# A change to a kernel

A Trainium2 kernel in raw Bass. Each change is traced through the code before it is run; then its result is given, and at the end why.

## The inputs

From the reference program:

~~~python
D_MODEL = 1024
BATCH = 1
SEQ = 1024
DEPTH = 2
QBLOCK = 128
WINDOW = 128
EPS = 1e-6
ROPE_THETA = 10000.0
MLA_HEADS = D_MODEL // 128
MLA_Q_RANK = D_MODEL // 4
MLA_KV_RANK = D_MODEL // 8
MLA_NOPE = 64
MLA_ROPE = 32
MLA_V = 64
SWA_HEADS = D_MODEL // 128
SWA_KV_HEADS = SWA_HEADS // 4
SWA_HEAD_DIM = 64
FOX_HEADS = D_MODEL // 64
FOX_HEAD_DIM = 64
FOX_WIDTH = FOX_HEADS * FOX_HEAD_DIM
FORGET_BIAS_INIT = 2.0
EVEN_WIDTH = MLA_HEADS * MLA_V + SWA_HEADS * SWA_HEAD_DIM
EVEN_SPLITS = (MLA_Q_RANK, MLA_KV_RANK, MLA_ROPE, SWA_HEADS * SWA_HEAD_DIM,
               SWA_KV_HEADS * SWA_HEAD_DIM, SWA_KV_HEADS * SWA_HEAD_DIM, EVEN_WIDTH)
ODD_SPLITS = (FOX_WIDTH, FOX_WIDTH, FOX_WIDTH, FOX_HEADS, FOX_WIDTH)
N_EVEN = (DEPTH + 1) // 2
N_ODD = DEPTH // 2
DEPTH_2 = 1
MIX_WIDTH = D_MODEL
MLSTM_WIDTH = D_MODEL // 2
MLSTM_HEADS = 4
MLSTM_HEAD_DIM = MLSTM_WIDTH // MLSTM_HEADS
CHUNK = 64
CONV_WIDTH = 4
POOL_WIDTH = MIX_WIDTH - MLSTM_WIDTH
MEM_LEN = 256
def setup_inputs(seed=0):
    out = dict(first_inputs(seed))
    for name, value in second_inputs(seed + 1).items():
        if name != "x":
            out[name + "_2"] = value
    return out
def setup_inputs(seed=0):
    import zlib
    import numpy as np
    out = dict(_drawn_inputs(seed))
    spreads = {}
    factors = {'e_g_in': 3.056,
     'e_g_q_a': 8.0,
     'e_g_kv_a': 8.0,
     'e_sinks': 36.514,
     'b_i_2': 64.0,
     'head_norm_g_2': 4.912,
     'router_bias_2': 2.912,
     'ln_moe_b_2': 2.853,
     'o_g_in': 8.0,
     'o_b_f': 5.364,
     'pool_scale_2': 3.677}
    for name, (base, spread) in spreads.items():
        noise = np.random.default_rng([zlib.crc32(name.encode()), seed]).standard_normal(out[name].shape)
        drawn = base * np.exp(spread * noise) if base else spread * noise
        out[name] = __import__('jax').numpy.asarray(drawn.astype(out[name].dtype))
    for name, factor in factors.items():
        out[name] = (out[name] * factor).astype(out[name].dtype)
    return out
~~~

## The kernel

This version passes the check below. Parts that the changes do not touch are left out, as marked.

~~~python
from contextlib import ExitStack
import concourse.bass as bass
from concourse import mybir
F32 = mybir.dt.float32
BF16 = mybir.dt.bfloat16
I32 = mybir.dt.int32
U32 = mybir.dt.uint32
ALU = mybir.AluOpType
ACT = mybir.ActivationFunctionType
AXX = mybir.AxisListType.X
MUL, ADD, SUB, MAX, MIN = ALU.mult, ALU.add, ALU.subtract, ALU.max, ALU.min
S = 1024
D = 1024
NT = 8
NK = 8
# ... lines 16 to 42 left out
KW = 256
class Event:
    def __init__(self, sem, base=0):
        self.sem, self.base, self.n = sem, base, 0
# ... lines 47 to 50 left out
    def again(self, n=0):
        at = self.block(n)
        return Event(self.sem, self.base + at)
# ... lines 54 to 60 left out
    def wait_ge(self, event, value):
        if value > self.seen.get(id(event), 0):
            self.eng.wait_ge(event.sem, event.base + value)
            self.seen[id(event)] = value
class Chain:
    def __init__(self, eng, sem):
        self.eng, self.sem, self.n = eng, sem, 0
# ... lines 68 to 70 left out
    def done(self):
        self.eng.wait_ge(self.sem, self.n)
def program(nc, x, positions, e_g_in, e_w_in, e_g_q_a, e_w_q_up, e_g_kv_a, e_w_kv_up, e_sinks, e_w_out,
# ... lines 74 to 78 left out
    with ctx:
        def event(name):
            return Event(ctx.enter_context(nc.semaphore(name)))
        vec, act, pe, pool, sync = nc.vector, nc.scalar, nc.tensor, nc.gpsimd, nc.sync
        A = ctx.enter_context(nc.sbuf_tensor("arena", [128, 52920], F32))
        PS = ctx.enter_context(nc.psum_tensor("banks", [128, 4096], F32))
# ... lines 85 to 101 left out
        HT = area(32 * KW).rearrange("p (k s) -> p k s", k=8)
        OT = area(32 * KW).rearrange("p (k s) -> p k s", k=8)
        WR = [area(16 * KW) for _ in range(4)]
        X0 = top[0]
# ... lines 106 to 111 left out
        def scr(kb, words):
            return SCR[:, int(kb * KW):int(kb * KW) + words]
        def bank(b, n=1):
            return PS[:, 512 * b:512 * (b + n)]
        def cols(buf, t):
            return buf[:, :, 128 * t:128 * t + 128]
        def tiled(buf, k):
            return buf.rearrange("p (k c) -> p k c", k=k)
# ... lines 120 to 125 left out
        def mm(o, a, b, start, stop):
            return pe.matmul(o, a, b, start=start, stop=stop)
# ... lines 128 to 135 left out
        def landed(eng, name):
            eng.wait_ge(*w_at[name])
# ... lines 138 to 159 left out
        wq = [tiled(weights(f"cross {j}", turns[j], 1), 8) for j in range(2)]
# ... lines 161 to 164 left out
        V = Waits(vec)
        C = Waits(act)
        P = Waits(pe)
        G = Waits(pool)
        Y = Waits(sync)
        vs = Chain(vec, c_v.sem)
        cs = Chain(act, c_a.sem)
        gs = Chain(pool, event("pool_step").sem)
# ... lines 173 to 185 left out
        def meet(eng, stage):
            for e, n in stage:
                eng.wait_ge(e, n)
# ... lines 189 to 209 left out
        lat_proj, lat_sq, lat_eps, lat_root = event("latents_projected"), event("latents_squared"), event("latents_variance"), event("latents_root")
        lat_normed, lat_turned, lat_out = event("latents_normed"), event("latents_turned"), event("latents_out")
# ... lines 212 to 397 left out
        def pool_entry():
# ... lines 399 to 401 left out
            for i in range(NT + 2):
# ... lines 403 to 406 left out
                if i >= 2:
                    s = an2[(i - 2) % 3]
                    G.wait_ge(lat_eps, i - 1)
                    root(s[:, 4:6], s[:, 2:4]).then_inc(lat_root.sem, 1)
# ... lines 411 to 448 left out
        def act_queries():
            meet(C, entry_over)
            for i in range(NT + 1):
                if i < NT:
# ... lines 453 to 457 left out
                    act.activation(VM[:, i, :], gb, ACT.Copy, scale=0.5).then_inc(v_out.sem, 1)
                if i >= 1:
                    t = i - 1
                    C.wait_ge(q_turned, 2 * t + 1)
                    act.activation(QT8[0:96, 0:4, 128 * t:128 * t + 128], tiled(bank(4)[0:96, :], 4),
                                   ACT.Copy).then_inc(qt_a.sem, 1)
# ... lines 464 to 490 left out
        f_pe, f_a, gate_done = event("filler_projected"), event("filler_out"), event("gate_ready")
        class Pairs:
# ... lines 493 to 512 left out
            def emptied(self, eng, key):
                k = self.turn[key]
                if k % 2:
                    eng.wait_ge(pt_a, self.a + k // 2 + 1)
                else:
                    eng.wait_ge(pt_v, self.v + k // 2 + 1)
# ... lines 519 to 574 left out
        def act_pairs(st, exponentials, filler):
            for s in range(st.n + 1):
                if s < st.n:
                    exponentials(s)
                if s >= 1:
                    for dst, src in turned_out(st, C, s - 1, 0):
                        act.activation(dst, src, ACT.Copy).then_inc(pt_a.sem, 1)
                filler(s)
                if s >= 1:
                    for dst, src in turned_out(st, C, s - 1, 1):
                        act.activation(dst, src, ACT.Copy).then_inc(pt_a.sem, 1)
                    if s % 4 == 0 and st.by_act(("o", s // 4 - 1)):
                        st.turned(C, ("o", s // 4 - 1))
                        C.wait_ge(og_done, st.og + s // 4 - 1)
                        act.activation(st.GRT, bank(5), ACT.Copy).then_inc(pt_a.sem, 1)
        def dve_pairs(st, largest, gate, gate_ready, filler):
            for s in range(st.n + 2):
# ... lines 592 to 605 left out
                if s >= 2 and (s - 2) % 4 == 3:
# ... lines 607 to 609 left out
                    vec.tensor_tensor(OT[:, g // 2, 512 * (g % 2):512 * (g % 2) + 512], bank(6), st.GRT, MUL).then_inc(og_done.sem, 1)
# ... lines 611 to 621 left out
        def act_gate(src, u, free):
            C.wait_ge(gate_done, free)
            act.activation(GE[u % 2][:, 0:128], src, ACT.Tanh, scale=0.5).then_inc(f_a.sem, 1)
        def dve_gate(dst, src, u, f):
            V.wait_ge(f_a, f)
# ... lines 627 to 641 left out
        def pe_mla_unit(q, u):
# ... lines 643 to 650 left out
            m.then_inc(f_pe.sem, 1)
        def pe_mla_first(u):
            P.wait_ge(f_a, mla.fa + u - 3)
            P.wait_ge(gate_done, mla.g + mla_gates(u - 3))
            pe_mla_unit(0, u)
        def pe_mla_filler(s):
# ... lines 657 to 659 left out
            for u in MLA_STEPS[s % 8]:
                if MLA_UNITS[u][0] == "k":
                    P.wait_ge(f_a, mla.fa + 10 * q + u)
                    P.wait_ge(og_done, mla.og + 2 * (q - 1))
                else:
                    P.wait_ge(f_a, mla.fa + 10 * q + (u - 1 if u in (3, 5) else u))
                    P.wait_ge(gate_done, mla.g + 8 * q + mla_gates(u))
                pe_mla_unit(q, u)
        def act_mla_unit(q, u):
            C.wait_ge(f_pe, mla.f + 10 * q + u + 1)
            zb = mla_bank(q, u)
            kind, n = MLA_UNITS[u]
            if kind == "k":
# ... lines 673 to 675 left out
                m.then_inc(f_a.sem, 1)
# ... lines 677 to 690 left out
        def pe_mla_scores(s):
            p, t = s // 8, s % 8
            n = 128 * (t + 1)
            P.wait_ge(f_a, mla.fa + 10 * p + 5)
# ... lines 695 to 702 left out
        def pe_mla():
# ... lines 704 to 706 left out
            P.wait_ge(f_a, mla.fa + 9)
# ... lines 708 to 761 left out
        def pe_swa_unit(unit, b, free):
            P.wait_ge(f_a, swa_fa + free)
            P.wait_ge(gate_done, swa_g + swa_gates(free))
# ... lines 765 to 779 left out
            m.then_inc(f_pe.sem, 1)
        def act_swa_unit(unit, b):
            kind, q, j = unit
            C.wait_ge(f_pe, swa_f + SWA_UNITS.index(unit) + 1)
            if kind == "k":
# ... lines 785 to 788 left out
                m.then_inc(f_a.sem, 1)
            elif kind == "v":
                act.activation(VS[:, j, :], bank(b)[:, 0:128], ACT.Copy, scale=0.5).then_inc(f_a.sem, 1)
            elif kind == "q":
                C.wait_ge(ws_done, 8 * (q - 1))
                act.activation(QS[q % 2][:, 512 * j:512 * j + 512], bank(b), ACT.Copy, scale=0.125).then_inc(f_a.sem, 1)
# ... lines 795 to 809 left out
        def pe_swa():
# ... lines 811 to 814 left out
            for s in range(32 + 3):
                if s < 32:
# ... lines 817 to 821 left out
                    P.wait_ge(f_a, swa_fa + swa_queries(p))
# ... lines 823 to 862 left out
        def act_swa():
# ... lines 864 to 866 left out
            for s in range(32 + 3):
# ... lines 868 to 877 left out
                if 1 <= s <= 32:
# ... lines 879 to 883 left out
                    act.activation(tiled(PW[i % 8], 2)[:, :, lo:256], tiled(bank(4 + k % 2), 2)[:, :, lo:256],
                                   ACT.Copy).then_inc(sw_out.sem, 1)
                for unit in swa_steps(s)[1:]:
                    act_swa_unit(unit, swa_bank(unit))
                if s >= 6 and s % 4 == 2:
# ... lines 889 to 892 left out
                    act.activation(GRTS, bank(4 + k % 2), ACT.Copy).then_inc(sw_out.sem, 1)
# ... lines 894 to 938 left out
        def sp_window():
            wi = e_w_in[0]
            Y.wait_ge(f_pe, swa_f)
# ... lines 942 to 946 left out
            Y.wait_ge(f_pe, swa_f + swa_queries(3))
# ... lines 948 to 962 left out
        def act_turned(st, t):
            C.wait_ge(x_turned, st.turn + 2 * t + 1)
            act.activation(HT[:, 0:4, 128 * t:128 * t + 128], tiled(bank(4), 4), ACT.Copy).then_inc(ht_a.sem, 1)
        def dve_turned(st, t):
            V.wait_ge(x_turned, st.turn + 2 * t + 2)
            vec.tensor_copy(HT[:, 4:8, 128 * t:128 * t + 128], tiled(bank(5), 4)).then_inc(ht_v.sem, 1)
# ... lines 969 to 1006 left out
            def bank(self, p, i):
                return bank((7 * (p - self.first) + i) % 4)
        def pe_pair(st, p, i):
            n = p - st.first
            e = st.lefts[n % 2]
            left, right = ((st.rows(2 * p, 0), st.weight(0, 0)), (st.rows(2 * p, 1), st.weight(1, 0)), (e[1], st.right[1]),
                           (e[0], st.right[0]), (e[2], st.weight(1, 1)), (st.rows(2 * p + 1, 0), st.weight(0, 1)),
                           (st.rows(2 * p + 1, 1), st.right[2]))[i]
            if 7 * n + i >= 4:
                n4, i4 = divmod(7 * n + i - 4, 7)
                if i4 == 0:
                    P.wait_ge(st.p1_done, n4 + 1)
                elif i4 in (4, 6):
                    P.wait_ge(res_done, st.res + 2 * (n4 + st.first) + i4 // 2 - 1)
                else:
                    P.wait_ge(st.passed, 5 * n4 + i4)
            if i == 2:
                P.wait_ge(st.right_v, 2)
                P.wait_ge(st.left, n + 1)
# ... lines 1026 to 1031 left out
            m.then_inc(st.made.sem, 1)
# ... lines 1033 to 1037 left out
        def pe_out_pairs(st, names, before, more=None, ahead=None):
# ... lines 1039 to 1063 left out
        def act_pair_first(st, p):
            n = p - st.first
            C.wait_ge(st.made, 7 * n + 1)
            C.wait_ge(st.passed, 5 * n - 3)
            C.wait_ge(st.added, 4 * n - 3)
            act.activation(st.p1, st.bank(p, 0), ACT.Copy).then_inc(st.p1_done.sem, 1)
        def act_pairs_rms(st, before, stored, made=0):
# ... lines 1071 to 1082 left out
        def act_pair_scale(st, t, xb):
            x_landed(C, xb, t)
            act.activation(XB[t % 3], XB[t % 3], ACT.Copy, scale=ALPHA).then_inc(st.scaled.sem, 1)
        def act_pairs_ln(st, before, xb, ahead=None):
# ... lines 1087 to 1098 left out
        def dve_pair_right(st):
            vec.tensor_tensor(st.right[0], st.weight(0, 1), st.weight(0, 0), SUB).then_inc(st.right_v.sem, 1)
            V.wait_ge(st.right_v, 1)
            vec.tensor_tensor(st.right[1], st.weight(1, 1), st.right[0], SUB).then_inc(st.right_v.sem, 1)
        def dve_pair(st, p, i):
            n = p - st.first
            a, b, zb = XB[2 * p % 3], XB[(2 * p + 1) % 3], st.bank(p, i)
            V.wait_ge(st.made, 7 * n + i + 1)
# ... lines 1107 to 1127 left out
        def dve_pairs_rms(st, names, before, xb, gains, made=0):
# ... lines 1129 to 1152 left out
        def pool_left_pair(st, p):
            n = p - st.first
            e = st.lefts[n % 2]
            a11, a12, a21, a22 = st.rows(2 * p, 0), st.rows(2 * p, 1), st.rows(2 * p + 1, 0), st.rows(2 * p + 1, 1)
            G.wait_ge(st.made, 7 * n - 7)
# ... lines 1158 to 1162 left out
            pool.tensor_tensor(e[2], a12, e[1], SUB).then_inc(st.left.sem, 1)
        def pool_pairs(st, names, before, xb, root_of):
# ... lines 1165 to 1168 left out
            G.wait_ge(st.right_v, 1)
            for p in range(st.first, 4):
                n = p - st.first
                a, b = XB[2 * p % 3], XB[(2 * p + 1) % 3]
                if n == 0:
                    for t in range(1, 2 * st.first):
                        root_of(st, t)
                    G.wait_ge(proj_done, st.proj + 2 * st.first)
                    pool.tensor_tensor(st.weight(0, 1), st.weight(1, 1), st.weight(0, 1), SUB).then_inc(st.right_p.sem, 1)
                for t in (2 * p, 2 * p + 1):
                    if st.scaled is None:
                        x_landed(G, xb, t)
                    else:
                        G.wait_ge(st.scaled, t + 1)
                    if t == 2 * p:
                        G.wait_ge(st.p1_done, n + 1)
                        pool.tensor_tensor(a[:, 0:512], a[:, 0:512], st.p1, ADD).then_inc(st.added.sem, 1)
                        if n == 0:
                            G.wait_ge(st.right_v, 2)
                            pool.tensor_tensor(st.right[2], st.weight(1, 0), st.right[1], SUB).then_inc(st.right_p.sem, 1)
                G.wait_ge(st.passed, 5 * n + 2)
                pool.tensor_tensor(b[:, 0:512], b[:, 0:512], st.u2, ADD).then_inc(st.added.sem, 1)
                G.wait_ge(st.passed, 5 * n + 3)
# ... lines 1192 to 1197 left out
        def pool_rms_root(st, i):
            s = ent[i % 3]
            G.wait_ge(eps_done, st.eps + i + 1)
            root(s[:, 2:3], s[:, 1:2]).then_inc(pow_done.sem, 1)
        def pool_ln_root(st, i):
            s = lnst[i % 3]
            G.wait_ge(eps_done, st.eps + i + 1)
# ... lines 1205 to 1235 left out
        RIGHT = [tiled(WR[3][:, 0:2048], 4), tiled(WR[3][:, 2048:4096], 4), tiled(A[:, X0:X0 + 2048], 4)]
# ... lines 1237 to 1374 left out
        def act_fox_unit(unit):
# ... lines 1376 to 1378 left out
            act.activation((QF, KF)[j][0][:, 512 * n:512 * n + 512], fox_bank(unit), ACT.Copy,
                           scale=(0.125, 1.0)[j]).then_inc(ring_a.sem, 1)
        def pe_quad(n, j, part=0, parts=1):
# ... lines 1382 to 1384 left out
            left, right = ((w[0][0], right_part(0, 0)), (e[1], RIGHT[1]), (w[0][1], right_part(1, 0)), (e[0], RIGHT[0]),
# ... lines 1386 to 1411 left out
        def act_quad_first(n):
            c11, f = quad_places(n)[0], quad_places(n)[4]
# ... lines 1414 to 1416 left out
            act.activation(c11, bank(6 + 7 * n % 2), ACT.Copy, scale=f).then_inc(quad_a.sem, 1)
        def act_gate_tanh(q):
            for n in range(2):
                C.wait_ge(quad_v, 14 * q + (7, 5)[n])
                C.wait_ge(gates_done, 2 * q - 1 + n)
                act.activation(GX[n], OT[:, q, 512 * n:512 * n + 512], ACT.Tanh, scale=0.5).then_inc(tanh_done.sem, 1)
        def dve_quad(n, j):
            c11, c12, c21, c22, f = quad_places(n)
            zb = bank(6 + (7 * n + j) % 2)
            V.wait_ge(quad_made, 7 * n + j + 1)
            if j == 1:
                V.wait_ge(quad_a, n + 1)
                vec.scalar_tensor_tensor(c21, zb, f, c11, MUL, ADD).then_inc(quad_v.sem, 1)
            elif j == 2:
                vec.scalar_tensor_tensor(c11, zb, f, c11, MUL, ADD).then_inc(quad_v.sem, 1)
            elif j == 3:
                V.wait_ge(quad_v, 7 * n + 1)
                vec.scalar_tensor_tensor(c12, zb, f, c21, MUL, ADD).then_inc(quad_v.sem, 1)
            elif j == 4:
                V.wait_ge(quad_v, 7 * n + 3)
                vec.scalar_tensor_tensor(c21, c21, 1.0 / f, zb, MUL, ADD).then_inc(quad_v.sem, 1)
                vec.scalar_tensor_tensor(c22, c12, 1.0 / f, zb, MUL, ADD).then_inc(quad_v.sem, 1)
            elif j == 5:
                vec.scalar_tensor_tensor(c12, zb, f, c12, MUL, ADD).then_inc(quad_v.sem, 1)
            else:
                V.wait_ge(quad_v, 7 * n + 4)
                vec.tensor_tensor(c21, c21, zb, ADD).then_inc(quad_v.sem, 1)
        def pool_left(n):
# ... lines 1445 to 1447 left out
            if n >= 2:
                G.wait_ge(quad_made, 7 * n - 7)
# ... lines 1450 to 1454 left out
            pool.tensor_tensor(e[2], w[0][1], e[1], SUB).then_inc(left_made.sem, 1)
        def pool_right():
            b11, b12, b21, b22 = right_part(0, 0), right_part(0, 1), right_part(1, 0), right_part(1, 1)
            pool.tensor_tensor(RIGHT[0], b12, b11, SUB).then_inc(right_made.sem, 1)
            G.wait_ge(right_made, 1)
            pool.tensor_tensor(RIGHT[1], b22, RIGHT[0], SUB).then_inc(right_made.sem, 1)
            stored_all(G)
            G.wait_ge(right_made, 2)
            pool.tensor_tensor(RIGHT[2], b21, RIGHT[1], SUB).then_inc(right_made.sem, 1)
            G.wait_ge(ff_proj, 2)
            fox_made(G, ("k", 0, 1))
            pool.tensor_tensor(b12, b22, b12, SUB).then_inc(right_made.sem, 1)
# ... lines 1467 to 1592 left out
        def act_fox():
# ... lines 1594 to 1601 left out
            for u in range(FOX_STEPS):
# ... lines 1603 to 1605 left out
                if u % 2:
                    C.wait_ge(vt_turned, u)
                    C.wait_ge(st_pv, u - 1)
                    act.activation(VF[:, 0:4, :], tiled(bank(4), 4), ACT.Copy).then_inc(vt_a.sem, 1)
                    C.wait_ge(vt_turned, u + 1)
                    act.activation(VF[:, 4:8, :], tiled(bank(5), 4), ACT.Copy).then_inc(vt_a.sem, 1)
# ... lines 1612 to 1743 left out
        def pool_fox():
# ... lines 1745 to 1747 left out
            for u in range(FOX_STEPS):
# ... lines 1749 to 1751 left out
                for h in range(2):
                    for i, (b, n, lo) in enumerate(fox_chunks(u)):
                        G.wait_ge(st_exp, fox_chunks_before(u, h) + i + 1)
# ... lines 1755 to 1788 left out
        class Units:
# ... lines 1790 to 1797 left out
            def bank(self, key):
                return bank(6 + self.of[key][0] % 2)
            def free(self, key):
                i = self.of[key][0]
                if i >= 2:
                    self.emptied(P, self.order[i - 2][0])
                return self.bank(key)
            def emptied(self, eng, key):
                _, by, n = self.of[key]
                if by == "a":
                    eng.wait_ge(f_a, self.a + n + 1)
                else:
                    eng.wait_ge(f_v, self.v + n + 1)
            def made(self, eng, key):
                eng.wait_ge(f_pe, self.p + self.of[key][0] + 1)
# ... lines 1813 to 1831 left out
        PSC = stats(4)
# ... lines 1833 to 1853 left out
        order = [(("ig", 0), "v"), (("ig", 1), "v")] + mix_order(0) + [("so", "v"), (("wb", 0, 0), "v"), (("wb", 0, 1), "v")]
# ... lines 1855 to 1901 left out
        def pe_mix_qk(h, w, n):
# ... lines 1903 to 1906 left out
            m.then_inc(f_pe.sem, 1)
        def pe_mix_vo(h, t):
# ... lines 1909 to 1911 left out
            m.then_inc(f_pe.sem, 1)
        def pe_mix_wb(h):
            P.wait_ge(gate_step, 7)
            for n in range(2):
                mm(mix.free(("wb", h, n)), SEL[0:4, 128 * h:128 * h + 128], T1[0:4, 512 * n:512 * n + 512], True,
                   True).then_inc(f_pe.sem, 1)
# ... lines 1918 to 1937 left out
        def act_mix_tanh(h, w):
            C.wait_ge(conv_done, 2 * h + w + 1)
            C.wait_ge(silu_done, 2 * h + w)
            act.activation(EX, CV[h % 2][w], ACT.Tanh, scale=0.5).then_inc(conv_exp.sem, 1)
        def act_mix_qk(h, w, n):
# ... lines 1943 to 1945 left out
            act.activation(zb[:, 3 + 512 * n:515 + 512 * n], mix.bank(("qk"[w], h, n)), ACT.Copy).then_inc(f_a.sem, 1)
        def act_mix_vo(h, t):
# ... lines 1948 to 1952 left out
            act.activation(VO[h % 2][:, t, 130:258], zb[:, 128:256], ACT.Tanh, scale=0.5).then_inc(f_a.sem, 1)
# ... lines 1954 to 2008 left out
        def pe_mix_gates(n):
# ... lines 2010 to 2012 left out
            m.then_inc(f_pe.sem, 1)
# ... lines 2014 to 2018 left out
        def pe_mix_gates_2():
# ... lines 2020 to 2025 left out
            mm(mix.free("so")[:, 0:32], ones_r[:, 0:128], SO4[0:4, :], True, True).then_inc(f_pe.sem, 1)
# ... lines 2027 to 2147 left out
        def act_mixer():
# ... lines 2149 to 2164 left out
            for s in range(32 + 3):
# ... lines 2166 to 2169 left out
                if s >= 3:
# ... lines 2171 to 2173 left out
                    act.activation(OT[:, h, 128 * t:128 * t + 128], bank(4)[:, 0:128], ACT.Copy).then_inc(hn_out.sem, 1)
# ... lines 2175 to 2211 left out
        def dve_chunk_out(i):
# ... lines 2213 to 2215 left out
            vs(vec.tensor_scalar(num[:, 0:128], num[:, 0:128], s[:, 8:9], s[:, 11:12], SUB, MUL))
# ... lines 2217 to 2219 left out
            mix.emptied(V, ("vo", h, t))
            vs.done()
            vec.scalar_tensor_tensor(HN[i % 4], VO[h % 2][:, t, 130:258], 1.0, num[:, 0:128], ADD, MUL).then_inc(hn_done.sem, 1)
        def dve_mixer():
# ... lines 2224 to 2234 left out
            mix.emptied(V, ("wb", 0, 1))
            dve_decay(0)
            for s in range(32 + 3):
                if s < 31:
                    mix.emptied(V, ("wb", (s + 1) // 8, 1))
# ... lines 2240 to 2253 left out
        def pool_mixer():
            for i in range(32):
                s = NUM[i % 5][:, 136:152]
                G.wait_ge(ch_eps, i + 1)
# ... lines 2258 to 2260 left out
        def pe_pools(s):
            for piece in POOLS.get(s, ()):
                g = piece[1]
                if piece[0] == "u":
                    n = piece[2]
                    landed(P, "pools")
                    ub = mix.free(piece)
                    for k in range(NK):
                        m = mm(ub, w_pin[:, k, 128 * g:128 * g + 128], HT[:, k, 512 * n:512 * n + 512], k == 0, k == 7)
                    m.then_inc(f_pe.sem, 1)
                else:
                    landed(P, "pool mix")
                    P.wait_ge(pool_in, 4 - g)
                    for n in range(2):
                        mm(mix.free(("pm", g, n)), w_pmix[:, g, :], UM[g % 2][:, 512 * n:512 * n + 512], True,
                           True).then_inc(f_pe.sem, 1)
        def act_pools(s):
            for piece in POOLS.get(s, ()):
                if piece[0] == "u":
# ... lines 2280 to 2284 left out
                    mix.made(C, piece)
                    act.activation(UP[1 - g % 2][:, 512 * n:512 * n + 512], mix.bank(piece), ACT.Copy).then_inc(f_a.sem, 1)
                else:
                    g = piece[1]
                    C.wait_ge(z_done, 24)
                    for n in range(2):
                        mix.made(C, ("pm", g, n))
                        act.activation(OT[:, 4 + g, 512 * n:512 * n + 512], mix.bank(("pm", g, n)), ACT.Identity,
                                       scale=PSC[:, g:g + 1]).then_inc(f_a.sem, 1)
        def dve_pools(s):
            for piece in POOLS.get(s - 1, ()):
                g = piece[1]
                if piece[0] == "u" and piece[2] == 1:
                    u, cur, sh = UP[1 - g % 2], UP[1 - g % 2], 1
                    win = 2 ** (g + 1)
                    mix.emptied(V, ("u", g, 1))
# ... lines 2301 to 2309 left out
                    if g < 2:
                        mix.made(V, ("pm", g + 2, 1))
                    vec.tensor_tensor(UM[g % 2][:, 0:16], cur[:, 0:16], u[:, 0:16], SUB)
                    vec.scalar_tensor_tensor(UM[g % 2][:, 16:1024], cur[:, 16:1024], 1.0 / win, u[:, 16:1024], MUL,
                                             SUB).then_inc(pool_in.sem, 1)
# ... lines 2315 to 2332 left out
        def dve_layer_norm(st, t, gains, stored, per):
# ... lines 2334 to 2339 left out
            vs(vec.tensor_scalar(xn, buf, s[:, 12:13], s[:, 15:16], SUB, MUL))
# ... lines 2341 to 2344 left out
        def dve_pairs_ln(st, names, before, gains, stored, per=16):
            meet(V, before)
            for name in names:
                landed(V, name)
# ... lines 2349 to 2375 left out
        x3_stored = over(*d_sn)
        out3_over = over(res_done, xn_done, ht_a, ht_v, x_turned) + out3.over
        def sp_out3():
            meet(Y, mix_over)
# ... lines 2380 to 2396 left out
        ent8 = [stats(12) for _ in range(3)]
        d_mem = d_aug[2].again()
        xs_done, xm_done, xe_done = event("cross_scores"), event("cross_max"), event("cross_exponentials")
        mem_turned, mem_a = event("memory_turned"), event("memory_out_by_act")
        mem_turned.block(4)
        mem_a.block(4)
        px_turned, px_a, px_v = mem_turned.again(), mem_a.again(), event("cross_out_by_dve")
        xv_done, xo_done = event("cross_values"), event("cross_scaled")
# ... lines 2405 to 2417 stand in the diff
            load_k(wx[3], w_xkv_2[0][:, 1536:2048], d_w[1])
            xu.made(Y, ("k", 0, 3))
            load_k(wq[0], w_xq_2[0][:, 0:512], d_w[0])
            xu.made(Y, ("k", 1, 3))
            load_k(wq[1], w_xq_2[0][:, 512:1024], d_w[2])
            xu.made(Y, ("v", 0, 1))
            load_k(w_o4[0], w_xo_2[0][:, 0:512], d_w[3])
            xu.made(Y, ("v", 1, 1))
            load_k(w_o4[1], w_xo_2[0][:, 512:1024], d_w[1])
        def pe_cross_keys(j, c):
            landed(P, f"memory {j}")
            kb = xu.free(("k", j, c))
            for k in range(NK):
                m = mm(kb[:, 0:256], wx[j][:, k, 128 * c:128 * c + 128], MT[:, k, :], k == 0, k == 7)
            m.then_inc(f_pe.sem, 1)
# ... lines 2433 to 2442 left out
        def pe_cross():
            meet(P, out3_over)
            for j in range(2):
                for c in range(4):
                    if (j, c) > (0, 1):
                        pe_cross_keys(j, c)
            for j in range(2):
                landed(P, f"memory {2 + j}")
                for t in range(2):
                    vb = xu.free(("v", j, t))
                    for k in range(NK):
# ... lines 2454 to 2467 stand in the diff
                    P.wait_ge(xe_done, s - 1)
                    sc = bank(2 * (s % 2), 2)
                    for h in range(4):
                        for k in range(2):
                            m = mm(sc[:, 256 * h:256 * h + 256], OT[:, 2 * h + k, 128 * s:128 * s + 128], KX[:, 2 * h + k, :],
                                   k == 0, k == 1)
                    m.then_inc(xs_done.sem, 1)
                for c in CROSS_VALUES.get(s, ())[:2]:
                    pe_cross_values(*c)
# ... lines 2477 to 2486 left out
        def pe_cross_values(g, c):
# ... lines 2488 to 2492 left out
            for k in range(2):
                m = mm(bank(6 + n % 2), VX[:, k, 128 * c:128 * c + 128], HT[:, 2 * (c // 2) + k, 512 * g:512 * g + 512],
                       k == 0, k == 1)
            m.then_inc(xv_done.sem, 1)
        def act_cross_values(g, c):
            if c % 2 == 0:
                C.wait_ge(xv_done, 8 * g + c + 1)
                act.activation(OT[:, c, 512 * g:512 * g + 512], bank(6), ACT.Copy).then_inc(ox_a.sem, 1)
        def dve_cross_values(g, c):
            if c % 2:
                V.wait_ge(xv_done, 8 * g + c + 1)
                vec.tensor_copy(OT[:, c, 512 * g:512 * g + 512], bank(7)).then_inc(ox_v.sem, 1)
        def act_cross_ahead():
            for t in range(2):
                for half in range(2):
                    C.wait_ge(mem_turned, 2 * t + half + 1)
                    act.activation(MT[:, 4 * half:4 * half + 4, 128 * t:128 * t + 128], tiled(bank(4 + half), 4),
                                   ACT.Copy).then_inc(mem_a.sem, 1)
        def act_cross():
            meet(C, out3_over)
            for j in range(2):
# ... lines 2514 to 2525 stand in the diff
                if 1 <= s <= NT:
                    t = s - 1
                    C.wait_ge(px_turned, 2 * t + 1)
                    act.activation(HT[:, 0:4, 128 * t:128 * t + 128], tiled(bank(4), 4), ACT.Copy).then_inc(px_a.sem, 1)
                if s < NT:
                    C.wait_ge(xm_done, s + 1)
                    C.wait_ge(px_turned, 2 * s - 2)
                    sc, e = bank(2 * (s % 2), 2), ent8[s % 3]
# ... lines 2534 to 2536 left out
                    m.then_inc(xe_done.sem, 1)
                for c in CROSS_VALUES.get(s, ())[2:]:
                    act_cross_values(*c)
        def dve_cross():
            meet(V, out3_over)
            for d, n in x3_stored:
                V.wait_ge(d, n)
            for j in range(2):
# ... lines 2545 to 2550 stand in the diff
                    vec.tensor_reduce(ent8[s % 3][:, 0:4], tiled(bank(2 * (s % 2), 2), 4), AXX, MAX,
                                      negate=True).then_inc(xm_done.sem, 1)
                for c in CROSS_VALUES.get(s, ())[:2]:
                    dve_cross_values(*c)
                if 1 <= s <= NT:
                    t = s - 1
                    V.wait_ge(px_turned, 2 * t + 2)
                    vec.tensor_copy(HT[:, 4:8, 128 * t:128 * t + 128], tiled(bank(5), 4)).then_inc(px_v.sem, 1)
# ... lines 2559 to 2579 left out
        IO = scr(0.5625, 128)
        d_r = d_aug[3].again()
        WD = [scr(24, 2048), scr(32, 2048)]
        d_d = [d.again() for d in d_aug[0:2]]
        def load_expert(e):
            buf = wgu[e]
            load_k(buf[:, :, 0:256], w_gate_2[0][ORDER[e]], d_w[turns[e % 4]])
            load_k(buf[:, :, 256:512], w_up_2[0][ORDER[e]], d_w[turns[e % 4]])
# ... lines 2588 to 2594 stand in the diff
            for d, n in x3_stored:
                Y.wait_ge(d, n)
            load(GN_L, row(ln_x_g_2[0]), d_g)
            load(BN_L, row(ln_x_b_2[0]), d_g)
            for t in range(3):
                load_tile(x3, t, out4)
            load(RW, router_w_2.rearrange("(k p) c -> p k c", p=128), d_r)
            load(RBs, row(router_bias_2), d_r)
            load(IO, cst[:, C_N:C_N + 128], d_r)
            def first_down():
                Y.wait_ge(out4.made, 28)
# ... lines 2606 to 2610 left out
        def pe_route(t):
            P.wait_ge(d_r, 48)
            for k in range(NK):
                m = mm(bank(6)[:, 16 * t:16 * t + 16], HT[:, k, 128 * t:128 * t + 128], RW[:, k, :], k == 0, k == 7)
# ... lines 2615 to 2630 left out
        TOK, GSL = rt(8), rt(32)
# ... lines 2632 to 2637 left out
        def act_route():
            C.wait_ge(r_done, NT)
            act.activation(SCO, bank(6)[:, 0:128], ACT.Exp, scale=-1.0).then_inc(r_exp.sem, 1)
# ... lines 2641 to 2654 left out
        def dve_route():
# ... lines 2656 to 2744 left out
            vs(vec.tensor_scalar(COL, COL, MAGIC, None, SUB))
# ... lines 2746 to 2791 left out
        OTf = [OT[:, k, :] for k in range(8)]
        XG = OTf[0:4]
        XT = [tiled(A[:, 12288 + 2048 * i:12288 + 2048 * i + 8 * NS], 8) for i in range(2)]
# ... lines 2795 to 2806 left out
        def gather(j):
            c = block_of(j)
            G.wait_ge(xg_turned, 2 * (j - 3))
# ... lines 2810 to 2812 left out
        def pool_moe():
            for d, n in x4_stored:
                G.wait_ge(d, n)
            meet(G, out4_over)
            G.wait_ge(r_index, 2)
            for j in range(4):
                gather(j)
            for y in range(8):
                for j in range(3 * y + 4, min(3 * y + 7, 24)):
                    gather(j)
                for i in range(3 * y, 3 * y + 3):
                    c = column(i)
                    G.wait_ge(ys_a, i + 1)
                    G.wait_ge(ys_v, i + 1)
                    G.wait_ge(d_put, 48 * y)
# ... lines 2828 to 2830 left out
        def sp_moe():
            meet(Y, out4_over)
# ... lines 2833 to 2870 left out
        def pe_moe():
# ... lines 2872 to 2876 left out
            for x in range(17):
                y = x // 2
                if x < 16:
# ... lines 2880 to 2883 left out
                    for m_ in range(4):
                        gb = bank(m_ // 2)[:, NS * (m_ % 2):NS * (m_ % 2) + NS]
                        for k in range(NK):
# ... lines 2887 to 2910 left out
        def act_moe_turned(j):
            C.wait_ge(xg_turned, 2 * j + 1)
            moe_turned(C, lambda dst, src: act.activation(dst, src, ACT.Copy), j, 0, bank(4), xt_a)
# ... lines 2914 to 2919 left out
        def act_moe():
            meet(C, out4_over)
# ... lines 2922 to 2924 left out
            for x in range(17):
                if x < 16:
                    C.wait_ge(gu_half, x + 1)
                    C.wait_ge(ht_done, x - 1)
                    act.activation(GEX[x % 2], bank(0)[:, 0:2 * NS], ACT.Tanh, scale=0.5).then_inc(ge_exp.sem, 1)
                for j in moe_turns(x)[:1]:
                    act_moe_turned(j)
                for i in moe_downs(x):
# ... lines 2933 to 2936 left out
                    act.activation(YS[i % 3][:, 0:512], bank((2, 6)[i % 2]), ACT.Identity,
                                   scale=GSL[:, c:c + 1]).then_inc(ys_a.sem, 1)
# ... lines 2939 to 2943 left out
        def dve_moe():
            meet(V, out4_over)
# ... lines 2946 to 2966 left out
        fb_w = [d.again() for d in d_w[0:2]]
        for d_, n_ in ((xg_turned, 48), (xt_a, 24), (ht_done, 16), (dn_done, 24), (ge_exp, 16)):
            d_.block(n_)
        fb_z, fb_h, fb_t, fb_tc, fb_y, fb_add, fb_x = (
            e.again() for e in (proj_done, ht_done, xg_turned, xt_a, dn_done, res_done, ge_exp))
# ... lines 2972 to 2976 left out
        def sp_all():
# ... lines 2978 to 2981 left out
            load(OT, x4.rearrange("(t p) c -> p t c", p=128), fb_x4)
# ... lines 2983 to 2989 left out
            for t in range(NT):
                sync.dma_start(x5[128 * t:128 * t + 128, :], OT[:, t, :]).then_inc(fb_st.sem, 16)
        def pe_all():
            for e in range(16):
                wb, wd = tiled(WR[e % 2], 8), tiled(WD[e % 2], 2)
                P.wait_ge(fb_w[e % 2], 48 * (e // 2 + 1))
                for t in range(NT):
# ... lines 2997 to 3001 left out
                    for k in range(NK):
                        m = mm(bank(6 + i % 2), HT[:, k, 128 * t:128 * t + 128], wb[:, k, :], k == 0, k == 7)
# ... lines 3004 to 3017 left out
        def act_all():
            for i in range(128):
                C.wait_ge(fb_z, i + 1)
                C.wait_ge(fb_t, i - 1)
                act.activation(HS[i % 2][:, 256:512], bank(6 + i % 2)[:, 0:256], ACT.Exp, scale=-1.0).then_inc(fb_x.sem, 1)
                C.wait_ge(fb_t, i + 1)
                C.wait_ge(fb_y, i - 1)
                act.activation(HF[i % 2], bank(4 + i % 2)[:, 0:256], ACT.Copy).then_inc(fb_tc.sem, 1)
        def dve_all():
            V.wait_ge(d_put, 384)
            V.wait_ge(fb_x4, 16)
            for i in range(128):
# ... lines 3030 to 3041 left out
                vec.tensor_tensor(OT[:, t, :], OT[:, t, :], bank(2 * (i % 2), 2), ADD).then_inc(fb_add.sem, 1)
# ... lines 3043 to 3061 left out
        def pool_last():
            for t in range(NT):
                s = lnst[t % 3]
                G.wait_ge(eps_done, fin.eps + t + 1)
                root(s[:, 15:16], s[:, 14:15]).then_inc(pow_done.sem, 1)
        def act_last():
            for t in range(NT):
                s = lnst[t % 3]
                C.wait_ge(mean_scaled, t + 1)
                act.activation(OTf[t], OTf[t], ACT.Identity, scale=s[:, 15:16], bias=s[:, 16:17]).then_inc(last_norm.sem, 1)
# ... lines 3072 to 3099 left out
        def pe_program():
# ... lines 3101 to 3110 left out
            pe_out_pairs(out4, ("out 4a", "out 4b"), cross_over, pe_route)
            pe_route_slots()
            pe_moe()
        def act_program():
# ... lines 3115 to 3124 left out
            act_pairs_ln(out4, cross_over, x_out4)
            act_route()
            act_moe()
        def dve_program():
# ... lines 3129 to 3138 left out
            dve_pairs_ln(out4, ("out 4a", "out 4b"), cross_over, g_out4 + 32, s_out4, 32)
            dve_route()
            dve_moe()
        def pool_program():
            pool_entry()
            pool_pairs(out1, ("out 1a", "out 1b"), swa_over, x_out1, pool_rms_root)
            pool_fox()
            pool_rms_root(out2, 0)
# ... lines 3147 to 3152 stand in the diff
        pe_program()
        act_program()
        dve_program()
        pool_program()
        for eng in (V, C, P, G, Y):
            eng.wait_ge(flag_done, 1)
            eng.before_branch()
        more = nc.values_load(FLG[0:1, 0:1], min_val=0, max_val=1)
        with nc.If(more == 1):
# ... lines 3162 to 3165 left out
            for eng in (V, C, P, G, Y):
                all_end(eng)
        for eng in (V, C, P, G, Y):
# ... lines 3169 to 3216 left out
~~~

## The check

Each version is built for the chip and then run in the instruction-level simulator with its race detector on. The run must end, and the outputs must be finite and agree with the reference within bounds. A version can fail by a data race, a semaphore race, a deadlock, NaN or inf, wrong values, a read of memory that it has not written, or a refusal by the build. The simulator fills memory that was never written with NaN and refuses most reads of bytes that still belong to an earlier tile.

## Change 1, to the kernel above

~~~diff
--- before.py
+++ after.py
@@ -2405,13 +2405,90 @@
         ox_a, ox_v = event("cross_rows_out_by_act"), event("cross_rows_out_by_dve")
         order = [(("k", j, c), "a") for j in range(2) for c in range(4)]
         order += [(("v", j, t), "v") for j in range(2) for t in range(2)]
-        order += [(("q", j, c, n), "a") for j in range(2) for c in range(4) for n in range(2)]
         xu = Units(order)
         for e in (xs_done, xm_done, xe_done, px_a, px_v, ox_a, ox_v, xo_done):
             e.block(NT)
         for e in (px_turned, xv_done):
             e.block(2 * NT)
         cross_over = over(ox_a, ox_v, px_a, px_v, xo_done, xv_done, px_turned)
+        XR = [tiled(scr(40, 2048), 4), tiled(scr(48, 2048), 4), tiled(A[:, X0:X0 + 2048], 4)]
+        XL = [[tiled(scr(2 * i, 512), 4) for i in range(3)], [tiled(scr(k, 512), 4) for k in (6, 56, 58)]]
+        qx_made, qx_first, qx_passed = lat_proj.again(28), lat_sq.again(4), lat_eps.again(28)
+        qx_left, qx_right = lat_root.again(4), lat_normed.again(4)
+        cross_over += [(qx_made, 28), (qx_first, 4), (qx_passed, 28)]
+        def cross_rows(k, n):
+            return HT[:, 4 * k:4 * k + 4, 512 * n:512 * n + 512]
+        def cross_columns(n, r, k):
+            c = 2 * (n % 2) + r
+            return wq[n // 2][:, 4 * k:4 * k + 4, 128 * c:128 * c + 128]
+        def cross_places(n):
+            c = 4 * (n // 2) + 2 * (n % 2)
+            return OT[:, c, 0:512], OT[:, c, 512:1024], OT[:, c + 1, 0:512], OT[:, c + 1, 512:1024]
+        def pe_cross_quad(n):
+            landed(P, f"cross {n // 2}")
+            e = XL[n % 2]
+            for i in range(7):
+                left, right = ((cross_columns(n, 0, 0), cross_rows(0, 0)), (cross_columns(n, 0, 1), cross_rows(1, 0)), (e[1], XR[1]),
+                               (e[0], XR[0]), (e[2], cross_rows(1, 1)), (cross_columns(n, 1, 0), cross_rows(0, 1)),
+                               (cross_columns(n, 1, 1), XR[2]))[i]
+                if 7 * n + i >= 4:
+                    n4, i4 = divmod(7 * n + i - 4, 7)
+                    if i4 == 0:
+                        P.wait_ge(qx_first, n4 + 1)
+                    else:
+                        P.wait_ge(qx_passed, 7 * n4 + (2, 1, 3, 4, 6, 7)[i4 - 1])
+                if i == 2:
+                    P.wait_ge(qx_right, 2)
+                    P.wait_ge(qx_left, n + 1)
+                elif i == 5:
+                    P.wait_ge(qx_right, 4)
+                for k in range(4):
+                    m = mm(bank((7 * n + i) % 4), left[:, k, :], right[:, k, :], k == 0, k == 3)
+                m.then_inc(qx_made.sem, 1)
+        def act_cross_quad(n):
+            C.wait_ge(qx_made, 7 * n + 1)
+            act.activation(cross_places(n)[0], bank(7 * n % 4), ACT.Copy, scale=1.0 / 16.0).then_inc(qx_first.sem, 1)
+        def dve_cross_quad(n):
+            c11, c12, c21, c22 = cross_places(n)
+            f, b = 1.0 / 16.0, [bank((7 * n + i) % 4) for i in range(7)]
+            V.wait_ge(qx_made, 7 * n + 2)
+            V.wait_ge(qx_first, n + 1)
+            V.wait_ge(qx_made, 7 * n + 3)
+            vec.scalar_tensor_tensor(c21, b[2], f, c11, MUL, ADD).then_inc(qx_passed.sem, 1)
+            vec.scalar_tensor_tensor(c11, b[1], f, c11, MUL, ADD).then_inc(qx_passed.sem, 1)
+            V.wait_ge(qx_made, 7 * n + 4)
+            V.wait_ge(qx_passed, 7 * n + 1)
+            vec.scalar_tensor_tensor(c22, b[3], f, c21, MUL, ADD).then_inc(qx_passed.sem, 1)
+            V.wait_ge(qx_made, 7 * n + 5)
+            V.wait_ge(qx_passed, 7 * n + 3)
+            vec.scalar_tensor_tensor(c12, b[4], f, c22, MUL, ADD).then_inc(qx_passed.sem, 1)
+            V.wait_ge(qx_made, 7 * n + 6)
+            vec.scalar_tensor_tensor(c22, b[5], f, c22, MUL, ADD).then_inc(qx_passed.sem, 1)
+            vec.scalar_tensor_tensor(c21, b[5], f, c21, MUL, ADD).then_inc(qx_passed.sem, 1)
+            V.wait_ge(qx_made, 7 * n + 7)
+            V.wait_ge(qx_passed, 7 * n + 6)
+            vec.scalar_tensor_tensor(c21, b[6], f, c21, MUL, ADD).then_inc(qx_passed.sem, 1)
+        def pool_cross():
+            meet(G, out3_over)
+            for d, n in x3_stored:
+                G.wait_ge(d, n)
+            pool.tensor_tensor(XR[0], cross_rows(0, 1), cross_rows(0, 0), SUB).then_inc(qx_right.sem, 1)
+            G.wait_ge(qx_right, 1)
+            pool.tensor_tensor(XR[1], cross_rows(1, 1), XR[0], SUB).then_inc(qx_right.sem, 1)
+            G.wait_ge(qx_right, 2)
+            pool.tensor_tensor(XR[2], cross_rows(1, 0), XR[1], SUB).then_inc(qx_right.sem, 1)
+            pool.tensor_tensor(cross_rows(0, 1), cross_rows(1, 1), cross_rows(0, 1), SUB).then_inc(qx_right.sem, 1)
+            for n in range(4):
+                landed(G, f"cross {n // 2}")
+                G.wait_ge(qx_made, 7 * n - 7)
+                a11, a12, a21, a22 = [cross_columns(n, r, k) for r in range(2) for k in range(2)]
+                e = XL[n % 2]
+                gs(pool.tensor_tensor(e[0], a21, a22, ADD))
+                gs.done()
+                gs(pool.tensor_tensor(e[1], e[0], a11, SUB))
+                gs(pool.tensor_tensor(a21, a11, a21, SUB))
+                gs.done()
+                pool.tensor_tensor(e[2], a12, e[1], SUB).then_inc(qx_left.sem, 1)
         def sp_cross():
             meet(Y, out3_over)
             load_k(wx[2], w_xkv_2[0][:, 1024:1536], d_w[3])
@@ -2454,14 +2531,9 @@
                         m = mm(vb, MT[:, k, 128 * t:128 * t + 128], wx[2 + j][:, k, :], k == 0, k == 7)
                     m.then_inc(f_pe.sem, 1)
             for j in range(2):
-                landed(P, f"cross {j}")
-                for c in range(4):
-                    for n in range(2):
-                        qb = xu.free(("q", j, c, n))
-                        for k in range(NK):
-                            m = mm(qb, wq[j][:, k, 128 * c:128 * c + 128], HT[:, k, 512 * n:512 * n + 512], k == 0, k == 7)
-                        m.then_inc(f_pe.sem, 1)
-            xu.emptied(P, ("q", 1, 3, 1))
+                pe_cross_quad(2 * j)
+                pe_cross_quad(2 * j + 1)
+            P.wait_ge(qx_passed, 28)
             xu.emptied(P, ("v", 1, 1))
             for s in range(NT + 2):
                 if s < NT:
@@ -2514,12 +2586,8 @@
                 for c in range(4):
                     xu.made(C, ("k", j, c))
                     act.activation(KX[:, 4 * j + c, :], xu.bank(("k", j, c))[:, 0:256], ACT.Copy).then_inc(f_a.sem, 1)
-            for j in range(2):
-                for c in range(4):
-                    for n in range(2):
-                        xu.made(C, ("q", j, c, n))
-                        act.activation(OT[:, 4 * j + c, 512 * n:512 * n + 512], xu.bank(("q", j, c, n)), ACT.Copy,
-                                       scale=1.0 / 16.0).then_inc(f_a.sem, 1)
+            for n in range(4):
+                act_cross_quad(n)
             for s in range(NT + 2):
                 for c in CROSS_VALUES.get(s, ())[:2]:
                     act_cross_values(*c)
@@ -2545,6 +2613,8 @@
                 for t in range(2):
                     xu.made(V, ("v", j, t))
                     vec.tensor_copy(VX[:, t, 512 * j:512 * j + 512], xu.bank(("v", j, t))).then_inc(f_v.sem, 1)
+            for n in range(4):
+                dve_cross_quad(n)
             for s in range(NT + 2):
                 if s < NT:
                     V.wait_ge(xs_done, s + 1)
@@ -2588,7 +2658,7 @@
         def load_down(e):
             load_k(tiled(WD[e % 2], 2), w_down_2[0][ORDER[e]], d_d[e % 2])
         def sp_out4():
-            xu.made(Y, ("q", 1, 3, 1))
+            Y.wait_ge(qx_made, 28)
             load_expert(0)
             load_expert(1)
             meet(Y, cross_over)
@@ -3147,6 +3217,7 @@
             pool_pairs(out2, out2_names, fox_over, x_out2, pool_rms_root)
             pool_mixer()
             pool_pairs(out3, ("out 3a", "out 3b"), mix_over, x_out3, pool_ln_root)
+            pool_cross()
             pool_pairs(out4, ("out 4a", "out 4b"), cross_over, x_out4, pool_ln_root)
             pool_moe()
         sp_program()
~~~

### Trace

1. The diff, in order.
- Unit list: the sixteen `("q", …)` keys leave `order`, so `xu` holds 8 `k` and 4 `v` keys.
- New buffers: `XR` (scratch 40–48 and 48–56 KB, and 2048 words at `X0`) and `XL` (scratch 0–8 and 56–60 KB).
- New events `qx_*` come from `lat_*.again(..)`, and `cross_over` gains three entries.
- New PE, ACT, DVE and Pool functions compute the queries with seven half-size products per `n`, in banks 0–3.
- `pe_cross`, `act_cross` and `dve_cross` call them; `sp_out4` waits on `qx_made` 28; `pool_program` gains `pool_cross()`.

2. Algebra. Let B11, B12, B21, B22 be `cross_rows(0,0)`, `(0,1)`, `(1,0)`, `(1,1)`, and let A be the weight columns by (r, k).
- Pool right side: XR0 = B12−B11, XR1 = B22−XR0, XR2 = B21−XR1, and B12 becomes B22−B12.
- Pool left side: e0 = A21+A22, e1 = e0−A11, A21 becomes A11−A21, e2 = A12−e1.
- The products are P0 = A11·B11, P1 = A12·B21, P2 = e1·XR1, P3 = e0·XR0, P4 = e2·B22, P5 = (A11−A21)(B22−B12), P6 = A22·XR2.
- DVE forms c21 = P0+P2, c11 = P0+P1, c22 = c21+P3, c12 = c22+P4, c22 += P5, c21 += P5, c21 += P6.
- This is Winograd's form: C12 = P0+P2+P3+P4, C22 = P0+P2+P3+P5, C21 = P0+P2+P5+P6. Every term carries 1/16 once. The signs hold.

3. Output places. For n = 0, 1, 2, 3, `c` in `cross_places` is 0, 2, 4, 6. For n = 3, `cross_columns` takes `wq[1]` columns 256–383 and 384–511, which are output chunks 6 and 7. The removed code wrote `OT[:, 4 * j + c, …]`, the same chunks. Shapes are [128,4,128] by [128,4,512] into 512 words, one bank.

4. Bank reuse. DVE's increments within a quad release b2, b1, b3, b4, then b5 by two reads, then b6. Is `(2, 1, 3, 4, 6, 7)[i4 - 1]` the right count for each? For i4 = 1 it is 2 (b1), for 2 it is 1, for 5 it is 6 (both reads), for 6 it is 7. Index 4 waits `qx_first` 1, since product 0 is read by ACT alone. Index 10 (n=1, i=3) reuses bank 2 from index 6 and waits 7. Index 27 reuses bank 3 from index 23 = (3,2) and waits 22, the first release of quad 3. PE, ACT and DVE never hold one bank together.

5. Circular waits? DVE's first pass in quad 0 needs `qx_made` 3; indices 0–2 need no release, only `qx_right` 2 and `qx_left` 1 from Pool. Index 5 needs passed 2, available after made 3 and first 1. Index 7 needs passed 3, hence made 4. In quad 1, DVE's pass 8 needs made 10, that is index 9, which needs passed 6, hence made 6. Pool's n = 2 waits made 7 and n = 3 waits 14; PE then waits `qx_left` 3 at index 16. `wq[1]` is loaded after `xu.made(Y, ("k", 1, 3))`, before the quads on PE. No cycle.

6. DVE dependencies. The Trainium skill, VectorE page, says the pipeline drain does not make a same-engine read-after-write safe. Reading c21 into c22 waits passed 7n+1; c12 from c22 waits 7n+3; c22 += b5 is behind that wait; c21 += b6 waits 7n+6. ACT's c11 is covered by `qx_first` n+1. The overwrite of c11 after its read in the preceding instruction is a write after a read with no wait between the two. Each read after a write has a closing line.

7. Pool dependencies. The GPSIMD page says consecutive instructions are no barrier between cores; here each elementwise core reads its own partitions, and waits are present anyway. XR1 waits `qx_right` 1, XR2 and the in-place B12 wait 2, so XR0 has finished reading old B12. Overwriting a21 follows `gs.done()` after e0 read it; e2 follows a second `gs.done()`. PE uses changed a21 at i = 5 after `qx_left` n+1, and changed B12 after `qx_right` 4. No product reads old B12 or old A21. Reuse of `XL[0]` at n = 2 waits made 7, past quad 0's last product. All operands lie in SBUF, which GPSIMD may touch.

8. Neighbouring users of those bytes. ACT and DVE write HT from `px_turned`, which PE signals after the quads; PE had waited `qx_right` 4, so Pool's HT reads are done too. `load_expert` waits `qx_made` 28, which implies all Pool work on `wq` through `qx_left` 4. Scores take banks 0–3 after `P.wait_ge(qx_passed, 28)`, which covers ACT's reads through `qx_first`. Removing the wait on `("q", 1, 3, 1)` leaves banks 6 and 7 guarded by `xu.emptied(P, ("v", 1, 1))`, with v(1,0) emptied earlier by the same DVE.

9. New scratch. Pool writes only after `out3_over` and `x3_stored`, so earlier tenants of out3 and the stored tiles are gone. IO at 0.5625 KB and the x3 tiles are loaded after `meet(Y, cross_over)`. Could `KX`, `VX` or `MT` overlap `XR` or `XL`? Their placing lines are left out. `WD` at 24–40 KB stays clear.

10. Semaphore bases. Does `lat_proj.again(28)` start above the entry's increments? `again` takes `at = self.block(n)`, and uses such as `st.turn + 2 * t + 1` are consistent with `block` giving the old count. Whether the entry blocked its `lat_*` counts is in left-out lines; an unblocked count would let waits pass early. The same omission hides whether `over` gives a list for `+=`. Neither is shown to be wrong. The explicit pairs fit `meet`, and `qx_made` 28, `qx_first` 4, `qx_passed` 28 match 4·7, 4 and 28.

11. Weighing. The riskiest new access is Pool's in-place change of B12 and A21 under PE's reads; `P.wait_ge(qx_right, 4)` and `P.wait_ge(qx_left, n + 1)` close it. Remaining doubt lies in the unseen placement of `KX`, `VX`, `MT` and in the event bases. The printed lines point to a version that ends with right values and no race.

Verdict before the run: it passes the check (chance of passing: 77 in 100).

### Result

The version passed the check. It also gave the right result on a Trainium2 chip.

## Why change 1 passed

A near version failed with a data race:

~~~text
PsumBankConflict: PSUM bank conflict (core 0): PE WRITE(banks) and the earlier DVE READ(banks) both use PSUM bank 1, partitions 0-31, and nothing orders them: the earlier instruction is DVE instruction #2219 and engine PE is only synchronized with DVE instructions through #2218.
[cut]
~~~

From that version to this one:

~~~diff
--- before.py
+++ after.py
@@ -2437,5 +2437,5 @@
                         P.wait_ge(qx_first, n4 + 1)
                     else:
-                        P.wait_ge(qx_passed, 7 * n4 + i4 + i4 // 5)
+                        P.wait_ge(qx_passed, 7 * n4 + (2, 1, 3, 4, 6, 7)[i4 - 1])
                 if i == 2:
                     P.wait_ge(qx_right, 2)
~~~

The place that the near version broke is the release of PSUM banks to the tensor engine. `dve_cross_quad` reads `b[2]` first and `b[1]` second, so `qx_passed` 7n+1 frees product 2's bank and 7n+2 frees product 1's. The line `P.wait_ge(qx_passed, 7 * n4 + (2, 1, 3, 4, 6, 7)[i4 - 1])` carries that swap.

The near version had `7 * n4 + i4 + i4 // 5`, which gives 1, 2, 3, 4, 6, 7. The two formulas differ only at i4 = 1 and 2. At i4 = 2 the near one waits longer than needed; at i4 = 1 it waits one count too few. For product 5 of quad 0 (bank 5 % 4 = 1) it waits for 1, the read of `b[2]`, while the read of `b[1]` in bank 1 may still run.

The message fits: PE writes bank 1 and is synchronized through #2218, while #2219 is the unordered DVE read. Likely #2218 reads `b[2]` and #2219 reads `b[1]`; quad 0 is the only one whose product 1 lies in bank 1.

The rule comes from the message, and the Trainium skill's PSUM page agrees: two engines may not access one bank and quadrant at once, so a wait must order them.

The trace in hindsight. The forecast was right. Step 4 decided it: it took the release order as "b2, b1, b3, b4" and gave i4 = 1 the count 2 and i4 = 2 the count 1, which are exactly the counts the near version got wrong. Recounted: index 5 waits 2, index 10 waits 7, index 27 waits 22.

Step 11 named Pool's in-place changes as the riskiest access; the near run failed at the bank release that step 4 had closed.

Steps 9 and 10 left open the placement of `KX`, `VX` and `MT`, the event bases and the type `over` returns; the build, the simulator pass and the right result on the chip leave no sign of a fault there. Step 8's `px_turned` signalling and step 9's earlier tenants rest partly on left-out lines.

To carry over. When a change rotates matmul products through a few PSUM banks, list the order in which the consumer actually reads them and check each reuse wait against that order rather than the order of production.
